# A change to a kernel

A Trainium2 kernel in Tile for eight cores. Each change is traced through the code before it is run; then its result is given, and at the end why.

## The inputs

From the reference program:

~~~python
D_MODEL = 2048
BATCH = 1
SEQ = 256
DEPTH = 2
N_HEADS = 8
HEAD_DIM = 128
ATTN_W = N_HEADS * HEAD_DIM
CONV_CH = D_MODEL // 2
CONV_K = 31
FFN_HIDDEN = ((8 * D_MODEL // 3 + 255) // 256) * 256
PLE_DIM = 256
Q_BLOCK = 128
EPS = 1e-6
IN_COLS = 2 * CONV_CH + 3 * ATTN_W + N_HEADS + 2 * D_MODEL
NEG_INF = -1e30
kernel_name = "hybrid_conformer_fox_gated_trunk"
_drawn_inputs = setup_float32
def setup_float32(seed: int = 0) -> dict:
    key = jax.random.key(0)
    ks = jax.random.split(key, 20)
    f32 = jnp.float32
    def w(k, shape, fan_in):
        return jax.random.normal(k, shape, f32) * (fan_in ** -0.5)
    def gain(k, shape):
        return 1.0 + 0.02 * jax.random.normal(k, shape, f32)
    return {
        "x": jax.random.normal(ks[0], (BATCH, SEQ, D_MODEL), f32),
        "p": jax.random.normal(ks[1], (DEPTH, BATCH, SEQ, PLE_DIM), f32),
        "norm_mix_g": gain(ks[2], (DEPTH, D_MODEL)),
        "w_in": w(ks[3], (DEPTH, D_MODEL, IN_COLS), D_MODEL),
        "b_forget": 2.0 + 0.1 * jax.random.normal(ks[4], (DEPTH, N_HEADS), f32),
        "conv_w": w(ks[5], (DEPTH, CONV_K, CONV_CH), CONV_K),
        "conv_b": 0.02 * jax.random.normal(ks[6], (DEPTH, CONV_CH), f32),
        "conv_ln_g": gain(ks[7], (DEPTH, CONV_CH)),
        "conv_ln_b": 0.02 * jax.random.normal(ks[8], (DEPTH, CONV_CH), f32),
        "w_conv_out": w(ks[9], (DEPTH, CONV_CH, D_MODEL), CONV_CH),
        "w_attn_out": w(ks[10], (DEPTH, ATTN_W, D_MODEL), ATTN_W),
        "w_out": w(ks[11], (DEPTH, D_MODEL, D_MODEL), D_MODEL),
        "norm_ffn_g": gain(ks[12], (DEPTH, D_MODEL)),
        "w_gate_up": w(ks[13], (DEPTH, D_MODEL, 2 * FFN_HIDDEN), D_MODEL),
        "w_down": w(ks[14], (DEPTH, FFN_HIDDEN, D_MODEL), FFN_HIDDEN),
        "norm_ple_g": gain(ks[15], (DEPTH, D_MODEL)),
        "w_ple_gate": w(ks[16], (DEPTH, D_MODEL, D_MODEL), D_MODEL),
        "w_ple_proj": w(ks[17], (DEPTH, PLE_DIM, D_MODEL), PLE_DIM),
        "final_g": gain(ks[18], (D_MODEL,)),
    }
def setup_float32(seed=0):
    import zlib
    import numpy as np
    out = dict(_drawn_inputs(seed))
    spreads = {}
    factors = {'norm_mix_g': 4.308,
     'b_forget': 3.949,
     'conv_b': 3.081,
     'conv_ln_g': 5.787,
     'conv_ln_b': 6.8,
     'norm_ffn_g': 3.315,
     'norm_ple_g': 8.0,
     'final_g': 2.844}
    for name, (base, spread) in spreads.items():
        noise = np.random.default_rng([zlib.crc32(name.encode()), seed]).standard_normal(out[name].shape)
        drawn = base * np.exp(spread * noise) if base else spread * noise
        out[name] = __import__('jax').numpy.asarray(drawn.astype(out[name].dtype))
    for name, factor in factors.items():
        out[name] = (out[name] * factor).astype(out[name].dtype)
    return out
def setup_inputs():
    return {k: jnp.asarray(v).astype(jnp.bfloat16) for k, v in setup_float32(0).items()}
~~~

## The kernel

This version passes the check below. Parts that the changes do not touch are left out, as marked.

~~~python
import concourse.bass as bass
from concourse import mybir
from concourse.masks import make_identity
BF = mybir.dt.bfloat16
HF = mybir.dt.float16
F32 = mybir.dt.float32
ALU = mybir.AluOpType
ACT = mybir.ActivationFunctionType
SH = ("core_a", "core_b", "hbm")
DEPTH, S, D, CH, K, HID = 2, 256, 2048, 1024, 31, 5632
EPS = 1e-6
HL = HID // 8
NT = 16
SCALE = 128 ** -0.5
def input_shard_spec():
    return {
        "b_forget": (None, SH),
        "conv_w": (None, None, SH),
        "conv_b": (None, SH),
        "conv_ln_g": (None, SH),
        "conv_ln_b": (None, SH),
        "w_conv_out": (None, None, SH),
        "w_attn_out": (None, None, SH),
        "w_out": (None, None, SH),
        "norm_ffn_g": (None, SH),
        "w_down": (None, None, SH),
        "norm_ple_g": (None, SH),
        "w_ple_gate": (None, None, SH),
        "w_ple_proj": (None, None, SH),
        "final_g": (SH,),
    }
def kernel(tc, ins, outs):
    nc = tc.nc
    out = outs[0]
    sp, act, dve, pool, pe = nc.sync, nc.scalar, nc.vector, nc.gpsimd, nc.tensor
    pid = nc.partition_id()
    from contextlib import ExitStack
    with ExitStack() as es:
        P = lambda name, bufs: es.enter_context(tc.sbuf_pool(name=name, bufs=bufs))
        cst, wp, ax, msg, tmp, sm = P("cst", 1), P("wp", 1), P("ax", 1), P("msg", 1), P("tmp", 1), P("sm", 2)
        zp = P("zp", 2)
        mmp = es.enter_context(tc.psum_pool(name="mmp", bufs=4))
        atp = es.enter_context(tc.psum_pool(name="atp", bufs=2))
        stp = es.enter_context(tc.psum_pool(name="stp", bufs=2))
        def PS(shape=(128, 512), dt=F32, pl=mmp, name="mm"):
            return pl.tile(list(shape), dt, name=name)
        s0 = ExitStack()
        s0.enter_context(tc.manual_schedule(engines={mybir.EngineType.PE, mybir.EngineType.DVE, mybir.EngineType.Activation}))
        big = lambda name, dt=BF: wp.tile([128, 2816], dt, name=name)
        X0 = [big("w_dn0", HF), big("w_dn1", HF)]
        xrt = [big("w_dn2"), big("w_dn3")]
        we = wp.tile([128, 4096], HF, name="w_E")
        xsc = [wp.tile([128, 2048], HF, name="w_B"), we[:, 0:2048]]
        xr = [t[:, 0:2048] for t in xrt]
        pr = we[:, 2048:3072].bitcast(BF).rearrange("p (l h c) -> p l h c", l=DEPTH, h=2)
        xo = xrt[1][:, 2048:2560].rearrange("p (h c) -> p h c", h=2)
        for h in range(2):
            for q in range(2):
                sp.dma_start(out=xr[h][:, q * 1024:(q + 1) * 1024], in_=ins["x"][0][h * 128:(h + 1) * 128, q * 1024:(q + 1) * 1024])
        vec = cst.tile([78, 128], BF, name="vec")
        bfr = cst.tile([128, DEPTH], BF, name="bfr")
        gfin = cst.tile([128, 256], BF, name="gfin")
        g0r = cst.tile([16, 128], BF, name="g0r")
        R_MIX1, R_FFN, R_PLE, R_CB, R_LG, R_LB, R_CW = 0, 2, 6, 10, 12, 14, 16
        act.dma_start(out=g0r[:], in_=ins["norm_mix_g"][0].rearrange("(t p) -> t p", p=128))
        def load_small():
            sp.dma_start(out=vec[R_CW:R_CW + 62, :], in_=ins["conv_w"][:, :, :].rearrange("l k c -> (l k) c"))
            sp.dma_start(out=vec[R_CB:R_CB + 2, :], in_=ins["conv_b"][:, :])
            sp.dma_start(out=vec[R_LG:R_LG + 2, :], in_=ins["conv_ln_g"][:, :])
            sp.dma_start(out=vec[R_LB:R_LB + 2, :], in_=ins["conv_ln_b"][:, :])
            sp.dma_start(out=vec[R_FFN:R_FFN + 4, :], in_=ins["norm_ffn_g"][:, :].rearrange("l (t p) -> (l t) p", p=128))
            sp.dma_start(out=vec[R_PLE:R_PLE + 4, :], in_=ins["norm_ple_g"][:, :].rearrange("l (t p) -> (l t) p", p=128))
            sp.dma_start(out=vec[R_MIX1:R_MIX1 + 2, :], in_=ins["norm_mix_g"][1][bass.ds(pid * 256, 256)].rearrange("(t p) -> t p", p=128))
            sp.dma_start(out=bfr[:], in_=ins["b_forget"][:, 0].partition_broadcast(128))
        mhalf = cst.tile([128, 1], F32, name="mhalf")
        pool.memset(mhalf[:], -0.5)
        scr = cst.tile([128, 1], F32, name="scr")
        act.activation(scr[:], mhalf[:], ACT.Square)
        identH = cst.tile([128, 128], HF, name="identH")
        make_identity(nc, identH[:])
        ident = cst.tile([128, 128], BF, name="ident")
        make_identity(nc, ident[:])
        Hf = [ax.tile([128, 6144], BF, name=f"Hd{h}") for h in range(2)]
        Xd = [ax.tile([128, 8, 2, 128], HF, name=f"Xd{h}") for h in range(2)]
        Yd = [ax.tile([128, 8, 2, 128], HF, name=f"Yd{h}") for h in range(2)]
        Ud = [Hf[h][:, 2048:3072].bitcast(HF).rearrange("p (r f) -> p r f", r=8) for h in range(2)]
        Od = [Hf[h][:, 3072:4096].bitcast(HF).rearrange("p (r f) -> p r f", r=8) for h in range(2)]
        Hd = [Hf[h][:, 0:6144].bitcast(HF).rearrange("p (r t f) -> p r t f", r=8, t=6) for h in range(2)]
        Fd = [Hf[h][:, 0:2064].rearrange("p (r f) -> p r f", r=8) for h in range(2)]
        XdB = [t[:].bitcast(BF) for t in Xd]
        YdB = [t[:].bitcast(BF) for t in Yd]
        STX = [ax.tile([8, 128], F32, name=f"STX{h}") for h in range(2)]
        STY = [ax.tile([8, 128], F32, name=f"STY{h}") for h in range(2)]
        STC = [ax.tile([8, 256], F32, name=f"STC{h}") for h in range(2)]
        NS = 70
# ... lines 96 to 98 left out
        identF = cst.tile([128, 128], F32, name="identF")
        make_identity(nc, identF[:])
        hident = cst.tile([128, 128], BF, name="hident")
        pool.tensor_scalar_mul(hident[:], ident[:], 0.5)
        one1 = cst.tile([128, 1], F32, name="one1")
        pool.memset(one1[:], 1.0)
        onesW = cst.tile([128, 128], BF, name="onesW")
        pool.memset(onesW[:], 1.0)
        onesB = cst.tile([128, 1], BF, name="onesB")
        pool.memset(onesB[:], 1.0)
        o8x = cst.tile([8, 1], F32, name="o8x")
        pool.memset(o8x[:], 1.0 / D)
        o8c = cst.tile([8, 1], F32, name="o8c")
        pool.memset(o8c[:], 1.0 / CH)
        upF = cst.tile([128, 128], BF, name="upF")
        pool.memset(upF[:], 1.0)
        pool.affine_select(out=upF[:], in_=upF[:], compare_op=ALU.is_ge, fill=0.0, base=0, pattern=[[1, 128]], channel_multiplier=-1)
        mneg = cst.tile([128, 128], BF, name="mneg")
        pool.memset(mneg[:], 0.0)
        pool.affine_select(out=mneg[:], in_=mneg[:], compare_op=ALU.is_ge, fill=-1e30, base=0, pattern=[[-1, 128]], channel_multiplier=1)
        ub = cst.tile([128, 32 + S], HF, name="ub")
        pool.memset(ub[:, 0:32], 0.0)
        rcs, rbs, xs, vvs = [None, None], [None, None], [None, None], [None, None]
        onesH = cst.tile([128, 1], HF, name="onesH")
        pool.memset(onesH[:], 1.0)
        for h in range(2):
            rcs[h] = one1[:]
            rb = zp.tile([128, 128], F32, name=f"rb{h}")
            pool.memset(rb[:], 0.5)
            rbs[h] = rb
        W = {}
        DEP = [3]
        inflight = []
        def wdma(o, i):
            d = sp.dma_start(out=o, in_=i)
            if len(inflight) >= DEP[0]:
                tc.add_manual_dep(d.ins, inflight[-DEP[0]].ins.name,
                                  mybir.DependencyInfo(mybir.DependencyClass.Sync, mybir.DependencyReason.DATA), reason="bounded load queue")
            inflight.append(d)
        def load(l, part):
            def dma(t, o, i):
                wdma(o, i)
            wi = ins["w_in"][l].rearrange("(k p) c -> p k c", p=128)
            def wcols(name, c0, n, cw=None, pieces=2):
                t = wp.tile([128, NT, cw or n], BF, name=f"w_{name}")
                W[name] = t
                kk = NT // pieces
                for q in range(pieces):
                    dma(t, t[:, q * kk:(q + 1) * kk, 0:n], wi[:, q * kk:(q + 1) * kk, bass.ds(c0, n)])
                return t
            if part == "vf":
                t = wcols("vf", 4096 + pid * 128, 128, 129)
                wdma(t[:, :, 128:129], wi[:, :, bass.ds(5120 + pid, 1)])
            if part == "glu":
                wcols("a", pid * 128, 128)
                wcols("g", 1024 + pid * 128, 128)
            if part == "qk":
                wcols("q", 2048 + pid * 128, 128)
                wcols("k", 3072 + pid * 128, 128)
            if part == "gc":
                wcols("gc", 5128 + pid * 256, 256)
            if part == "ga":
                wcols("ga", 7176 + pid * 256, 256)
            def rows(name, src, nk, pieces):
                t = wp.tile([128, nk, 256], BF, name=f"w_{name}")
                W[name] = t
                v = src.rearrange("(k p) c -> p k c", p=128)
                kk = nk // pieces
                for q in range(pieces):
                    dma(t, t[:, q * kk:(q + 1) * kk, :], v[:, q * kk:(q + 1) * kk, :])
            if part == "co":
                t = wp.tile([128, 16, 256], BF, name="w_ple")
                for nm, o, src in (("co", 0, "w_conv_out"), ("ao", 8, "w_attn_out")):
                    W[nm] = t[:, o:o + 8, :]
                    dma(t, t[:, o:o + 8, :], ins[src][l].rearrange("(k p) c -> p k c", p=128))
            if part == "out":
                rows("out", ins["w_out"][l], 16, 2)
            if part == "ple":
                rows("pp", ins["w_ple_proj"][l], 2, 1)
                rows("ple", ins["w_ple_gate"][l], 16, 2)
            if part == "gu":
                v = ins["w_gate_up"][l].rearrange("(k p) c -> p k c", p=128)
                for nm, segs in (("A", ((0, 384),)), ("C", ((HID, 384),)), ("B", ((384, 320), (HID + 640, 64))), ("E", ((HID + 384, 256),))):
                    n = sum(x[1] for x in segs)
                    t = wp.tile([128, NT, n], BF, name=f"w_{nm}")
                    W[nm] = t
                    for q in range(4):
                        o = 0
                        for c0, w in segs:
                            dma(t, t[:, q * 4:q * 4 + 4, o:o + w], v[:, q * 4:q * 4 + 4, bass.ds(pid * HL + c0, w)])
                            o += w
            if part == "down":
                v = ins["w_down"][l].rearrange("(r x) c -> r x c", x=HL)
                for rp in range(4):
                    t = wp.tile([128, 11, 256], BF, name=f"w_dn{rp}")
                    W[f"dn{rp}"] = t
                    for q in range(2):
                        r = rp * 2 + q
                        dma(t, t[:, q * 5:q * 5 + 5, :], v[r, 0:640, :].rearrange("(j p) c -> p j c", p=128))
                        dma(t, t[q * 64:q * 64 + 64, 10, :], v[r, 640:704, :])
            if part == "fin":
                sp.dma_start(out=gfin[:], in_=ins["final_g"][:].partition_broadcast(128))
        load(0, "gc")
        load_small()
        load(0, "glu")
        for part in ("vf", "qk", "ga"):
            load(0, part)
        sp.dma_start(out=xo, in_=ins["x"][0][:, bass.ds(pid * 256, 256)].rearrange("(h p) c -> p h c", p=128))
        sp.dma_start(out=pr, in_=ins["p"][:, 0].rearrange("l (h p) c -> p l h c", p=128))
        DEP[0] = 2
        load(0, "co")
        load(0, "out")
        tpa = PS((128, 16), BF, atp, "at")
        pe.transpose(tpa[:], g0r[:], ident[0:16, 0:16])
        g0 = cst.tile([128, 16], F32, name="g0")
        dve.tensor_copy(g0[:], tpa[:])
        def warm(n):
            ps = PS((128, 128), F32, stp, "st")
            for _ in range(n):
                pe.matmul(ps[:], lhsT=ident[:], rhs=ident[:], start=True, stop=True)
        warm(32)
        def squares(h):
            ss = sm.tile([128, 2], F32, name="ss")
            for q in range(2):
                act.activation(xsc[h][:, q * 1024:(q + 1) * 1024], xr[h][:, q * 1024:(q + 1) * 1024], ACT.Square, accum_out=ss[:, q:q + 1])
            v = sm.tile([128, 1], F32, name="vv")
            dve.tensor_tensor(out=v[:], in0=ss[:, 0:1], in1=ss[:, 1:2], op=ALU.add)
            dve.tensor_scalar(out=v[:], in0=v[:], scalar1=1.0 / D, scalar2=EPS, op0=ALU.mult, op1=ALU.add)
            rc = sm.tile([128, 1], F32, name="rc")
            pool.tensor_tensor(out=rc[:], in0=v[:], in1=mhalf[:], op=ALU.pow)
            return rc
        def scale(h, rc):
            for q in range(2):
                sl = slice(q * 1024, (q + 1) * 1024)
                if h == 0:
                    dve.tensor_scalar(out=xsc[h][:, sl], in0=xr[h][:, sl], scalar1=rc[:], scalar2=None, op0=ALU.mult)
                else:
                    act.activation(xsc[h][:, sl], xr[h][:, sl], ACT.Copy, scale=rc[:])
        def to_features(h):
            for q in range(2):
                ps = PS((128, 8, 128), HF, mmp, "mm")
                for j in range(8):
                    k = q * 8 + j
                    pe.transpose(ps[:, j, :], xsc[h][:, k * 128:(k + 1) * 128], identH[:])
                dve.tensor_tensor(out=X0[h][:, q * 1024:(q + 1) * 1024].rearrange("p (k f) -> p k f", f=128), in0=ps[:],
                                  in1=g0[:, 8 * q:8 * q + 8].unsqueeze(2).to_broadcast([128, 8, 128]), op=ALU.mult)
        ra = squares(0)
        scale(0, ra)
        rb_ = squares(1)
        to_features(0)
        scale(1, rb_)
        to_features(1)
        s0.close()
        es.enter_context(tc.manual_schedule(engines={mybir.EngineType.PE, mybir.EngineType.DVE, mybir.EngineType.Activation}))
        X0v = [t[:, 0:2048].rearrange("p (r t f) -> p r t f", r=8, t=2) for t in X0]
        bfc = cst.tile([128, DEPTH], F32, name="bfc")
        V = cst.tile([128, 78], F32, name="V")
        Vln = cst.tile([128, 4], F32, name="Vln")
        Dg = cst.tile([128, K, 128], BF, name="Dg")
        def build_diag(l, q0, q1, eng=dve):
            n = q1 - q0
            eng.tensor_tensor(out=Dg[:, q0:q1, :], in0=ident[:].unsqueeze(1).to_broadcast([128, n, 128]),
                              in1=V[:, R_CW + K * l + q0:R_CW + K * l + q1].unsqueeze(2).to_broadcast([128, n, 128]), op=ALU.mult)
        pT = cst.tile([128, DEPTH, 2, S], BF, name="pT")
        def prep_p(l):
            ps = PS((128, 2, S), BF, atp, "at")
            for h in range(2):
                for t in range(2):
                    pe.transpose(ps[:, t, h * 128:(h + 1) * 128], pr[:, l, h, t * 128:(t + 1) * 128], ident[:])
            act.copy(pT[:, l], ps[:])
        def prep_xo(h):
            ps = PS((128, 2, 128), BF, atp, "at")
            for t in range(2):
                pe.transpose(ps[:, t, :], xo[:, h, t * 128:(t + 1) * 128], ident[:])
            x0 = cst.tile([128, 2, 128], F32, name=f"xs{h}")
            act.copy(x0[:], ps[:])
            xs[h] = x0
        pend = []
        def defer(n, fn):
            pend.append([n, fn])
        def tick(n=1):
            for e in pend:
                e[0] -= n
            while True:
                ready = [e for e in pend if e[0] <= 0]
                if not ready:
# ... lines 285 to 288 left out
        def drain():
            while pend:
                tick()
        def send(dst, src, pat):
            s_ = next(sems)
            inc = cc.remote_dma_broadcast_einops(dst, src, remote_sem=s_, repeat=pat)
            return (s_, inc, dst)
        def recv(tok):
            s_, inc, dst = tok
            cc.wait_inc(s_, inc, acquire=[dst])
        def send_x(h, t, key, dst, std, gcol, scaled=False):
            if t == 0:
                xm[h] = msg.tile([128, 2, 128], HF if scaled else BF, name=f"mx{h}")
                xq[h] = tmp.tile([128, 2, 128], BF, name=f"sq{h}")
# ... lines 303 to 312 left out
            def stat():
# ... lines 314 to 316 left out
                row = msg.tile([1, 256], F32, name=f"row{h}")[:, 0:128]
# ... lines 318 to 320 left out
        def recv_stat(h, key, std, rescale=False):
# ... lines 322 to 324 left out
            v = sm.tile([128, 1], F32, name=f"vv{h}")
            dve.tensor_scalar(out=v[:], in0=ps[:], scalar1=EPS, scalar2=None, op0=ALU.add)
            rc = sm.tile([128, 1], F32, name=f"rc{h}")
            pool.tensor_tensor(out=rc[:], in0=v[:], in1=mhalf[:], op=ALU.pow)
            if rescale:
                r2 = sm.tile([128, 1], F32, name=f"rr{h}")
# ... lines 331 to 334 left out
        def split(c, n=1):
            hl = sm.tile([128, 2, n], BF, name=f"hl{n}")
            dve.tensor_copy(hl[:, 0, :], c)
            dve.tensor_tensor(out=hl[:, 1, :], in0=c, in1=hl[:, 0, :], op=ALU.subtract)
            return hl
        def bcast_row(h):
# ... lines 341 to 343 left out
            rb = zp.tile([128, 128], F32, name=f"rb{h}")
# ... lines 345 to 349 left out
        bc3 = lambda ap, n: ap.unsqueeze(1).to_broadcast([128, n, 128])
        def fm(ps, c0, w, X, n=128, tk=True, rx=None):
            if rx is None:
                for k in range(NT):
                    pe.matmul(ps[:, c0:c0 + n], lhsT=w(k), rhs=X[:, k // 2, k % 2, :], start=k == 0, stop=k == NT - 1)
            i = 0
            for t in range(2 if rx else 0):
                recv(rx[t])
                for r in range(8):
                    pe.matmul(ps[:, c0:c0 + n], lhsT=w(2 * r + t), rhs=X[:, r, t, :], start=i == 0, stop=i == NT - 1)
                    i += 1
            if tk:
                tick()
        def s1_vf(l, h, st):
            ps = PS()
            X = st["X"][h]
            for k in range(NT):
                pe.matmul(ps[:, 0:129], lhsT=X[:, k // 2, k % 2, :], rhs=W["vf"][:, k, :], start=k == 0, stop=k == NT - 1)
            tick()
            def evac():
                vt = tmp.tile([128, 128], HF, name=f"v{h}")
                dve.tensor_scalar(out=vt[:], in0=ps[:, 0:128], scalar1=rcs[h], scalar2=None, op0=ALU.mult)
                st["v"][h] = vt
                if h == 0:
                    st["z"] = sm.tile([128, 2], F32, name="z")
                z = st["z"]
                dve.tensor_scalar(out=z[:, h:h + 1], in0=ps[:, 128:129], scalar1=rcs[h], scalar2=bfc[:, l:l + 1], op0=ALU.mult, op1=ALU.add)
                if h == 0:
                    return
                defer(2 if l == 0 else 4, lnf)
            def lnf():
                z = st["z"]
                nz = sm.tile([128, 2], F32, name="nz")
                dve.scalar_tensor_tensor(out=nz[:], in0=z[:], scalar=-1.0, in1=z[:], op0=ALU.mult, op1=ALU.min)
                e = sm.tile([128, 2], F32, name="ee")
                act.activation(e[:], nz[:], ACT.Exp)
                L = sm.tile([128, 2], F32, name="LL")
                act.activation(L[:], e[:], ACT.Ln, bias=1.0)
                nl = sm.tile([128, 2], F32, name="nl")
                mx = sm.tile([128, 2], F32, name="mx0")
                dve.tensor_scalar(out=mx[:], in0=z[:], scalar1=-1.0, scalar2=0.0, op0=ALU.mult, op1=ALU.max)
                dve.tensor_tensor(out=nl[:], in0=mx[:], in1=L[:], op=ALU.add)
                nlh = tmp.tile([128, 2, 2], BF, name="nlh")
                dve.tensor_copy(nlh[:, 0, :], nl[:])
                dve.tensor_tensor(out=nlh[:, 1, :], in0=nl[:], in1=nlh[:, 0, :], op=ALU.subtract)
                st["nl"] = nlh
            return evac
        def s1_glu(l, h, st, rx=None):
            ps = PS()
            fm(ps, 0, lambda k: W["a"][:, k, :], st["X"][h], rx=rx)
            fm(ps, 128, lambda k: W["g"][:, k, :], st["X"][h])
            def evac():
                z = zp.tile([128, 2, 128], F32, name="z")
                dve.tensor_tensor(out=z[:], in0=ps[:, 0:256].rearrange("p (t f) -> p t f", f=128), in1=bc3(rbs[h][:], 2), op=ALU.mult)
                t = tmp.tile([128, 128], F32, name="tglu")
                act.activation(t[:], z[:, 1, :], ACT.Tanh)
                dve.scalar_tensor_tensor(out=ub[:, 32 + h * 128:160 + h * 128], in0=t[:], scalar=1.0, in1=z[:, 0, :], op0=ALU.add, op1=ALU.mult)
            return evac
        def s1_qk(l, h, st):
            ps = PS()
            fm(ps, 0, lambda k: W["q"][:, k, :], st["X"][h])
            fm(ps, 128, lambda k: W["k"][:, k, :], st["X"][h])
            if h == 0:
                st["k"] = tmp.tile([128, S], HF, name="kT")
            def evac():
                q = tmp.tile([128, 128], HF, name=f"qT{h}")
                dve.scalar_tensor_tensor(out=q[:], in0=ps[:, 0:128], scalar=2.0 * SCALE, in1=rbs[h][:], op0=ALU.mult, op1=ALU.mult)
                dve.scalar_tensor_tensor(out=st["k"][:, h * 128:(h + 1) * 128], in0=ps[:, 128:256], scalar=2.0, in1=rbs[h][:], op0=ALU.mult, op1=ALU.mult)
                st["q"][h] = q
            return evac
        def s1_gate(l, h, st, i):
            ps = PS()
            nm = ("gc", "ga")[i]
            for c in range(2):
                fm(ps, c * 128, lambda k: W[nm][:, k, c * 128:(c + 1) * 128], st["X"][h], tk=c == 0)
            if i == 0:
                st["tg"][h] = tmp.tile([128, 4, 128], HF, name=f"tg{h}")
            z = zp.tile([128, 2, 128], F32, name="z")
            dve.tensor_tensor(out=z[:], in0=ps[:, 0:256].rearrange("p (t f) -> p t f", f=128), in1=bc3(rbs[h][:], 2), op=ALU.mult)
            act.activation(st["tg"][h][:, 2 * i:2 * i + 2, :], z[:], ACT.Tanh)
            tick()
        def conv(l, h, st):
            ps = PS((128, 128), F32, atp, "at")
            for j in range(K):
                c0 = 2 + j + h * 128
                pe.matmul(ps[:], lhsT=Dg[:, j, :], rhs=ub[:, c0:c0 + 128], start=j == 0, stop=j == K - 1)
            u1 = zp.tile([128, 128], HF, name="u1")
            u2 = zp.tile([128, 128], BF, name="u2")
            cb = V[:, R_CB + l:R_CB + l + 1]
            act.activation(u1[:], ps[:], ACT.Identity, bias=cb)
            act.activation(u2[:], ps[:], ACT.Square, bias=cb)
            def stat():
                p2 = PS((1, 256), F32, stp, "st")
                pe.matmul(p2[:, 0:128], lhsT=onesH[:], rhs=u1[:], start=True, stop=True)
                pe.matmul(p2[:, 128:256], lhsT=onesB[:], rhs=u2[:], start=True, stop=True)
                row = msg.tile([1, 256], F32, name=f"row{h}")[:, :]
                dve.tensor_copy(row, p2[:])
                toks["c", h] = send(STC[h][:], row, "R p f -> S (R p) f")
                defer(3, ln1)
            def ln1():
                recv(toks["c", h])
                ps = PS((128, 2), F32, stp, "st")
                for i in range(2):
                    pe.matmul(ps[:, i:i + 1], lhsT=STC[h][:, i * 128:(i + 1) * 128], rhs=o8c[:], start=True, stop=True)
                mv = sm.tile([128, 2], F32, name="mv")
                dve.tensor_copy(mv[:], ps[:])
                nv = sm.tile([128, 1], F32, name="nv")
                dve.scalar_tensor_tensor(out=nv[:], in0=mv[:, 0:1], scalar=mv[:, 0:1], in1=mv[:, 1:2], op0=ALU.mult, op1=ALU.subtract)
                dve.tensor_scalar(out=nv[:], in0=nv[:], scalar1=-1.0, scalar2=0.0, op0=ALU.mult, op1=ALU.max)
                dve.tensor_scalar(out=nv[:], in0=nv[:], scalar1=EPS, scalar2=None, op0=ALU.add)
                rr = sm.tile([128, 2], F32, name="rr")
                pool.tensor_tensor(out=rr[:, 0:1], in0=nv[:], in1=mhalf[:], op=ALU.pow)
                dve.scalar_tensor_tensor(out=rr[:, 1:2], in0=mv[:, 0:1], scalar=-1.0, in1=rr[:, 0:1], op0=ALU.mult, op1=ALU.mult)
                rr = split(rr[:], 2)
                defer(2, lambda: ln2(rr))
            def ln2(rr):
                p2 = PS((128, 256), F32, stp, "st")
                for i in range(2):
                    for q in range(2):
                        pe.matmul(p2[:, i * 128:(i + 1) * 128], lhsT=rr[:, q, i:i + 1].to_broadcast([128, 128]), rhs=ident[:], start=q == 0, stop=q == 1)
                t1 = tmp.tile([128, 128], F32, name="cn1")
                dve.tensor_tensor(out=t1[:], in0=u1[:], in1=p2[:, 0:128], op=ALU.mult)
                dve.tensor_tensor(out=t1[:], in0=t1[:], in1=p2[:, 128:256], op=ALU.add)
                zh = tmp.tile([128, 128], F32, name="cn2")
                dve.tensor_scalar(out=zh[:], in0=t1[:], scalar1=Vln[:, l:l + 1], scalar2=Vln[:, 2 + l:3 + l], op0=ALU.mult, op1=ALU.add)
                t = tmp.tile([128, 128], F32, name="cn1")
                act.activation(t[:], zh[:], ACT.Tanh)
                m = msg.tile([128, 128], HF, name=f"mu{h}")
                dve.scalar_tensor_tensor(out=m[:], in0=t[:], scalar=1.0, in1=zh[:], op0=ALU.add, op1=ALU.mult)
                toks["u", h] = send(Ud[h], m[:], "R p f -> S p R f")
            defer(3, stat)
            tick(2)
        def attn(l, h, st):
            n = 128 * (h + 1)
            def score():
                if st["nl"] is None:
                    defer(1, score)
                    return
                ps = PS((128, 256), F32, atp, "at")
                mm = []
                mm.append((slice(0, n), st["q"][h][:], st["k"][:, 0:n]))
                mm.append((slice(n - 128, n), ident[:], mneg[:]))
                for q in range(2):
                    nlb = lambda i: st["nl"][:, q, i:i + 1].to_broadcast([128, 128])
                    mm.append((slice(0, 128), nlb(0), upF[:]))
                    if h == 1:
                        mm.append((slice(128, 256), nlb(0), onesW[:]))
                        mm.append((slice(128, 256), nlb(1), upF[:]))
                for i, (sl, a, b) in enumerate(mm):
                    pe.matmul(ps[:, sl], lhsT=a, rhs=b, start=i == 0, stop=i == len(mm) - 1, skip_group_check=True)
                nm = sm.tile([128, 1], F32, name="nm")
                dve.tensor_reduce(out=nm[:], in_=ps[:, 0:n], axis=mybir.AxisListType.X, op=ALU.max, negate=True)
                pr_ = tmp.tile([128, 256], F32, name="pp")
                se = sm.tile([128, 1], F32, name="se")
                act.activation(pr_[:, 0:n], ps[:, 0:n], ACT.Exp, bias=nm[:], accum_out=se[:])
                ri = sm.tile([128, 1], F32, name="ri")
                dve.reciprocal(ri[:], se[:])
                pb = tmp.tile([128, 256], HF, name="pb")
                dve.tensor_scalar(out=pb[:, 0:n], in0=pr_[:, 0:n], scalar1=ri[:], scalar2=None, op0=ALU.mult)
                defer(2, lambda: tr(pb))
            def tr(pb):
                pt = PS((128, 2, 128), HF, atp, "at")
                for i in range(h + 1):
                    pe.transpose(pt[:, i, :], pb[:, i * 128:(i + 1) * 128], identH[:])
                pts = tmp.tile([128, 2, 128], HF, name="pts")
                act.copy(pts[:, 0:h + 1, :], pt[:, 0:h + 1, :])
                defer(1, lambda: pv(pts))
            def pv(pts):
                po = PS((128, 128), F32, atp, "at")
                for i in range(h + 1):
                    pe.matmul(po[:], lhsT=st["v"][i][:], rhs=pts[:, i, :], start=i == 0, stop=i == h)
                m = msg.tile([128, 128], HF, name=f"mo{h}")
                act.copy(m[:], po[:])
                toks["o", h] = send(Od[h], m[:], "R p f -> S p R f")
            defer(1 if l == 0 or h == 1 else 2, score)
        def s2(l, h, st):
            while ("u", h) not in toks or ("o", h) not in toks:
                tick()
            z = zp.tile([128, 4, 128], F32, name="z")
            m = msg.tile([128, 2, 128], HF, name=f"mm{h}")
            toks["m", h] = []
            tg = st["tg"][h].rearrange("p (i c) f -> p i c f", i=2)
            for c in range(2):
                ps = PS()
                for i, (nm, src, key) in enumerate((("co", Ud[h], "u"), ("ao", Od[h], "o"))):
                    if c == 0:
                        recv(toks.pop((key, h)))
                    for k in range(8):
                        pe.matmul(ps[:, i * 128:(i + 1) * 128], lhsT=W[nm][:, k, c * 128:(c + 1) * 128], rhs=src[:, k, :], start=k == 0, stop=k == 7)
                dve.scalar_tensor_tensor(out=z[:, c * 2:c * 2 + 2, :], in0=tg[:, :, c, :], scalar=1.0, in1=ps[:, 0:256].rearrange("p (i f) -> p i f", i=2), op0=ALU.add, op1=ALU.mult)
                dve.tensor_tensor(out=m[:, c, :], in0=z[:, c * 2, :], in1=z[:, c * 2 + 1, :], op=ALU.add)
                toks["m", h].append(send(Yd[h][:, :, c, :], m[:, c, :], "R p f -> S p R f"))
                tick()
        def s3(l, h):
            for c in range(2):
                ps = PS()
                fm(ps, c * 128, lambda k: W["out"][:, k, c * 128:(c + 1) * 128], Yd[h], tk=c == 0, rx=toks["m", h] if c == 0 else None)
                dve.scalar_tensor_tensor(out=xs[h][:, c, :], in0=ps[:, c * 128:(c + 1) * 128], scalar=0.5, in1=xs[h][:, c, :], op0=ALU.mult, op1=ALU.add)
                send_x(h, c, "x", XdB[h], STX[h], R_FFN + 2 * l)
        def s4(l, h):
            m = msg.tile([128, 6, 128], HF, name=f"mh{h}")
            toks["h", h] = []
            gw = lambda t: (lambda k: W["A"][:, k, t * 128:(t + 1) * 128]) if t < 3 else (lambda k: W["B"][:, k, (t - 3) * 128:(t - 2) * 128])
            uw = lambda t: (lambda k: W["C"][:, k, t * 128:(t + 1) * 128]) if t < 3 else (lambda k: W["E"][:, k, (t - 3) * 128:(t - 2) * 128])
            for c in range(3):
                ps = PS()
                z = zp.tile([128, 2, 2, 128], F32, name="z")
                tt = tmp.tile([128, 2, 128], F32, name="t256")
                for t in range(2):
                    j = 2 * c + t
                    if j == 5:
                        ps = PS()
                        fm(ps, 256, lambda k: W["B"][:, k, 256:384], XdB[h], tk=False)
                    else:
                        fm(ps, t * 256, gw(j), XdB[h], rx=toks["x", h] if j == 0 else None)
                        fm(ps, t * 256 + 128, uw(j), XdB[h], tk=j == 0)
                    if j == 0:
                        while ("sx", h) not in toks:
                            tick()
                        recv_stat(h, "x", STX[h])
                    if j == 1:
                        bcast_row(h)
                    if c == 2 and t == 0:
                        dve.tensor_tensor(out=z[:, 0], in0=ps[:, 0:256].rearrange("p (t f) -> p t f", f=128), in1=bc3(rbs[h][:], 2), op=ALU.mult)
                        act.activation(tt[:, 0], z[:, 0, 0, :], ACT.Tanh)
                        dve.scalar_tensor_tensor(out=tt[:, 0], in0=tt[:, 0], scalar=1.0, in1=z[:, 0, 0, :], op0=ALU.add, op1=ALU.mult)
                        dve.tensor_tensor(out=m[:, 4, :], in0=tt[:, 0], in1=z[:, 0, 1, :], op=ALU.mult)
                        toks["h", h].append(send(Hd[h][:, :, 4, :], m[:, 4, :], "R p f -> S p R f"))
                if c < 2:
                    dve.tensor_tensor(out=z[:].rearrange("p t i f -> p (t i) f"), in0=ps[:].rearrange("p (t f) -> p t f", f=128), in1=bc3(rbs[h][:], 4), op=ALU.mult)
                    act.activation(tt[:], z[:, :, 0, :], ACT.Tanh)
                    dve.scalar_tensor_tensor(out=tt[:], in0=tt[:], scalar=1.0, in1=z[:, :, 0, :], op0=ALU.add, op1=ALU.mult)
                    dve.tensor_tensor(out=m[:, 2 * c:2 * c + 2, :], in0=tt[:], in1=z[:, :, 1, :], op=ALU.mult)
                    toks["h", h].append(send(Hd[h][:, :, 2 * c:2 * c + 2, :], m[:, 2 * c:2 * c + 2, :], "R p t f -> S p R t f"))
                else:
                    dve.tensor_tensor(out=z[0:64, 1, 0, :], in0=ps[0:64, 256:384], in1=rbs[h][0:64, :], op=ALU.mult)
                    dve.tensor_tensor(out=z[0:64, 1, 1, :], in0=ps[64:128, 256:384], in1=rbs[h][64:128, :], op=ALU.mult)
                    act.activation(tt[0:64, 1], z[0:64, 1, 0, :], ACT.Tanh)
                    dve.scalar_tensor_tensor(out=tt[0:64, 1], in0=tt[0:64, 1], scalar=1.0, in1=z[0:64, 1, 0, :], op0=ALU.add, op1=ALU.mult)
                    dve.tensor_tensor(out=m[0:64, 5, :], in0=tt[0:64, 1], in1=z[0:64, 1, 1, :], op=ALU.mult)
                    toks["h", h].append(send(Hd[h][0:64, :, 5, :], m[0:64, 5, :], "R p f -> S p R f"))
                tick()
            toks.pop(("sx", h))
        def s5(l, h):
            pss = [PS(), PS()]
            HT = Hd[h].rearrange("p (a b) t f -> p a b t f", b=2)
            def part(js, c):
                ps = pss[c]
                for j in js:
# ... lines 599 to 619 left out
            if l == DEPTH - 1:
                def to_tok():
# ... lines 622 to 624 left out
                    xt = cst.tile([128, 256], F32, name=f"xt{h}")
# ... lines 626 to 628 left out
        def s6(l, h):
# ... lines 630 to 642 left out
            z = zp.tile([128, 2, 128], F32, name="z")
            t_ = tmp.tile([128, 2, 128], F32, name="t256")
# ... lines 645 to 651 left out
        def row_scale(h):
# ... lines 653 to 655 left out
            v = sm.tile([128, 1], F32, name=f"vv{h}")
            dve.tensor_scalar(out=v[:], in0=pc[:], scalar1=4.0, scalar2=4.0 * EPS, op0=ALU.mult, op1=ALU.add)
            rc = sm.tile([128, 1], F32, name=f"rc{h}")
            pool.tensor_tensor(out=rc[:], in0=v[:], in1=mhalf[:], op=ALU.pow)
            return rc
        def s6_last(l, h):
            ps = PS()
            p2 = PS((128, 256), F32, atp, "at")
            Y = YdB[h]
# ... lines 665 to 679 left out
            t_ = tmp.tile([128, 256], F32, name="t256")
# ... lines 681 to 683 left out
            ss = sm.tile([128, 1], F32, name="ss")
            sq = tmp.tile([128, 256], BF, name="sq0")
            act.activation(sq[:], t_[:], ACT.Square, accum_out=ss[:])
            m = msg.tile([128, 258], BF, name=f"mh{h}")
            dve.tensor_tensor(out=m[:, 0:256], in0=t_[:], in1=gfin[:], op=ALU.mult)
# ... lines 689 to 691 left out
        def final_recv(h):
            recv(toks["f", h])
            ss = sm.tile([128, 1], F32, name="ss")
            dve.tensor_reduce(out=ss[:], in_=Fd[h][:, :, 256:258], axis=mybir.AxisListType.XY, op=ALU.add)
            dve.tensor_scalar(out=ss[:], in0=ss[:], scalar1=1.0 / D, scalar2=EPS, op0=ALU.mult, op1=ALU.add)
            rc = sm.tile([128, 1], F32, name="rcf")
            pool.tensor_tensor(out=rc[:], in0=ss[:], in1=mhalf[:], op=ALU.pow)
            o = wp.tile([128, 8, 256], BF, name="w_a" if h else "w_g")
            dve.tensor_scalar(out=o[:, 0:6], in0=Fd[h][:, 0:6, 0:256], scalar1=rc[:], scalar2=None, op0=ALU.mult)
            act.activation(o[:, 6:8], Fd[h][:, 6:8, 0:256], ACT.Copy, scale=rc[:])
            sp.dma_start(out=out[0][h * 128:(h + 1) * 128, 0:1536], in_=o[:, 0:6].rearrange("p r f -> p (r f)"))
            act.dma_start(out=out[0][h * 128:(h + 1) * 128, 1536:2048], in_=o[:, 6:8].rearrange("p r f -> p (r f)"))
        for l in range(DEPTH):
            if l:
                for part in ("glu", "vf", "qk", "gc", "ga", "co", "out", "gu", "down"):
                    load(l, part)
            st = {"v": [None] * 2, "nl": None, "q": [None] * 2, "tg": [None] * 2, "X": X0v if l == 0 else [t[:] for t in Xd]}
            if l == 0:
                s1_gate(l, 0, st, 0)
                tpb = PS((128, 78), BF, atp, "at")
                pe.transpose(tpb[:], vec[:], ident[0:78, 0:78])
                dve.tensor_copy(V[:], tpb[:])
                dve.tensor_scalar(out=Vln[:], in0=V[:, R_LG:R_LG + 4], scalar1=0.5, scalar2=None, op0=ALU.mult)
                dve.tensor_copy(bfc[:], bfr[:])
                for q in range(16, K, 5):
                    build_diag(0, q, q + 5, pool)
                s1_gate(l, 1, st, 0)
                s1_glu(l, 0, st)()
                build_diag(0, 0, 8)
                s1_glu(l, 1, st)()
                build_diag(0, 8, 16)
                conv(l, 0, st)
                for h in range(2):
                    s1_vf(l, h, st)()
                conv(l, 1, st)
                for h in range(2):
                    s1_qk(l, h, st)()
                    attn(l, h, st)
                prep_xo(0)
                prep_xo(1)
                for part in ("gu", "down"):
                    load(0, part)
                s1_gate(l, 0, st, 1)
            else:
                for h in range(2):
                    e1 = s1_glu(l, h, st, toks["x", h])
                    while ("sx", h) not in toks:
                        tick()
                    recv_stat(h, "x", STX[h], rescale=True)
# ... lines 741 to 747 left out
                    s1_qk(l, h, st)()
                    conv(l, h, st)
                    if h == 1:
                        attn(l, 1, st)
                    s1_gate(l, h, st, 0)
                s1_gate(l, 0, st, 1)
            s2(l, 0, st)
            s1_gate(l, 1, st, 1)
# ... lines 756 to 778 left out
~~~

## The check

Each version is built for the chip and then run in the instruction-level simulator with its race detector on. The run must end, and the outputs must be finite and agree with the reference within bounds. A version can fail by a data race, a semaphore race, a deadlock, NaN or inf, wrong values, a read of memory that it has not written, or a refusal by the build. The simulator fills memory that was never written with NaN and refuses most reads of bytes that still belong to an earlier tile. Tile gives a tile its slot at its first write; tiles of one tag take their slots in the order in which the code first writes them, while other ready work may be reordered; a deadlock over slots is found when the kernel is built.

## Change 1, to the kernel above

~~~diff
--- before.py
+++ after.py
@@ -45,27 +45,28 @@
         def PS(shape=(128, 512), dt=F32, pl=mmp, name="mm"):
             return pl.tile(list(shape), dt, name=name)
         s0 = ExitStack()
-        s0.enter_context(tc.manual_schedule(engines={mybir.EngineType.PE, mybir.EngineType.DVE, mybir.EngineType.Activation}))
+        s0.enter_context(tc.manual_schedule(engines={mybir.EngineType.PE, mybir.EngineType.DVE, mybir.EngineType.Activation, mybir.EngineType.Pool}))
         big = lambda name, dt=BF: wp.tile([128, 2816], dt, name=name)
         X0 = [big("w_dn0", HF), big("w_dn1", HF)]
         xrt = [big("w_dn2"), big("w_dn3")]
-        we = wp.tile([128, 4096], HF, name="w_E")
-        xsc = [wp.tile([128, 2048], HF, name="w_B"), we[:, 0:2048]]
+        we = wp.tile([128, 10240], HF, name="w_B")
+        xsc = [we[:, 0:2048], we[:, 2048:4096]]
         xr = [t[:, 0:2048] for t in xrt]
-        pr = we[:, 2048:3072].bitcast(BF).rearrange("p (l h c) -> p l h c", l=DEPTH, h=2)
+        pr = we[:, 4096:5120].bitcast(BF).rearrange("p (l h c) -> p l h c", l=DEPTH, h=2)
         xo = xrt[1][:, 2048:2560].rearrange("p (h c) -> p h c", h=2)
         for h in range(2):
             for q in range(2):
                 sp.dma_start(out=xr[h][:, q * 1024:(q + 1) * 1024], in_=ins["x"][0][h * 128:(h + 1) * 128, q * 1024:(q + 1) * 1024])
-        vec = cst.tile([78, 128], BF, name="vec")
+        vec = cst.tile([14, 128], BF, name="vec")
+        cwr = cst.tile([64, 128], BF, name="cwr")
         bfr = cst.tile([128, DEPTH], BF, name="bfr")
         gfin = cst.tile([128, 256], BF, name="gfin")
         g0r = cst.tile([16, 128], BF, name="g0r")
-        R_MIX1, R_FFN, R_PLE, R_CB, R_LG, R_LB, R_CW = 0, 2, 6, 10, 12, 14, 16
+        R_MIX1, R_FFN, R_PLE, R_LG, R_LB, R_CW, R_CB = 0, 2, 6, 10, 12, 14, 76
         act.dma_start(out=g0r[:], in_=ins["norm_mix_g"][0].rearrange("(t p) -> t p", p=128))
+        act.dma_start(out=cwr[0:62, :], in_=ins["conv_w"][:, :, :].rearrange("l k c -> (l k) c"))
+        act.dma_start(out=cwr[62:64, :], in_=ins["conv_b"][:, :])
         def load_small():
-            sp.dma_start(out=vec[R_CW:R_CW + 62, :], in_=ins["conv_w"][:, :, :].rearrange("l k c -> (l k) c"))
-            sp.dma_start(out=vec[R_CB:R_CB + 2, :], in_=ins["conv_b"][:, :])
             sp.dma_start(out=vec[R_LG:R_LG + 2, :], in_=ins["conv_ln_g"][:, :])
             sp.dma_start(out=vec[R_LB:R_LB + 2, :], in_=ins["conv_ln_b"][:, :])
             sp.dma_start(out=vec[R_FFN:R_FFN + 4, :], in_=ins["norm_ffn_g"][:, :].rearrange("l (t p) -> (l t) p", p=128))
@@ -127,28 +128,32 @@
             pool.memset(rb[:], 0.5)
             rbs[h] = rb
         W = {}
-        DEP = [3]
+        PACE = [3.8]
         inflight = []
-        def wdma(o, i):
+        def wdma(o, i, us):
             d = sp.dma_start(out=o, in_=i)
-            if len(inflight) >= DEP[0]:
-                tc.add_manual_dep(d.ins, inflight[-DEP[0]].ins.name,
+            t, j = us, len(inflight) - 1
+            while j >= 0 and t < PACE[0]:
+                t += inflight[j][1]
+                j -= 1
+            if j >= 0:
+                tc.add_manual_dep(d.ins, inflight[j][0].ins.name,
                                   mybir.DependencyInfo(mybir.DependencyClass.Sync, mybir.DependencyReason.DATA), reason="bounded load queue")
-            inflight.append(d)
+            inflight.append((d, us))
         def load(l, part):
-            def dma(t, o, i):
-                wdma(o, i)
+            def dma(o, i, kb):
+                wdma(o, i, kb / 330.0)
             wi = ins["w_in"][l].rearrange("(k p) c -> p k c", p=128)
-            def wcols(name, c0, n, cw=None, pieces=2):
+            def wcols(name, c0, n, cw=None, pieces=4):
                 t = wp.tile([128, NT, cw or n], BF, name=f"w_{name}")
                 W[name] = t
                 kk = NT // pieces
                 for q in range(pieces):
-                    dma(t, t[:, q * kk:(q + 1) * kk, 0:n], wi[:, q * kk:(q + 1) * kk, bass.ds(c0, n)])
+                    dma(t[:, q * kk:(q + 1) * kk, 0:n], wi[:, q * kk:(q + 1) * kk, bass.ds(c0, n)], kk * 64)
                 return t
             if part == "vf":
                 t = wcols("vf", 4096 + pid * 128, 128, 129)
-                wdma(t[:, :, 128:129], wi[:, :, bass.ds(5120 + pid, 1)])
+                dma(t[:, :, 128:129], wi[:, :, bass.ds(5120 + pid, 1)], 290)
             if part == "glu":
                 wcols("a", pid * 128, 128)
                 wcols("g", 1024 + pid * 128, 128)
@@ -165,27 +170,28 @@
                 v = src.rearrange("(k p) c -> p k c", p=128)
                 kk = nk // pieces
                 for q in range(pieces):
-                    dma(t, t[:, q * kk:(q + 1) * kk, :], v[:, q * kk:(q + 1) * kk, :])
+                    dma(t[:, q * kk:(q + 1) * kk, :], v[:, q * kk:(q + 1) * kk, :], kk * 64)
             if part == "co":
                 t = wp.tile([128, 16, 256], BF, name="w_ple")
                 for nm, o, src in (("co", 0, "w_conv_out"), ("ao", 8, "w_attn_out")):
                     W[nm] = t[:, o:o + 8, :]
-                    dma(t, t[:, o:o + 8, :], ins[src][l].rearrange("(k p) c -> p k c", p=128))
+                    for q in range(2):
+                        dma(t[:, o + 4 * q:o + 4 * q + 4, :], ins[src][l].rearrange("(k p) c -> p k c", p=128)[:, 4 * q:4 * q + 4, :], 256)
             if part == "out":
-                rows("out", ins["w_out"][l], 16, 2)
+                rows("out", ins["w_out"][l], 16, 4)
             if part == "ple":
                 rows("pp", ins["w_ple_proj"][l], 2, 1)
-                rows("ple", ins["w_ple_gate"][l], 16, 2)
+                rows("ple", ins["w_ple_gate"][l], 16, 4)
             if part == "gu":
                 v = ins["w_gate_up"][l].rearrange("(k p) c -> p k c", p=128)
-                for nm, segs in (("A", ((0, 384),)), ("C", ((HID, 384),)), ("B", ((384, 320), (HID + 640, 64))), ("E", ((HID + 384, 256),))):
+                for nm, segs in (("A", ((0, 384),)), ("C", ((HID, 384),)), ("B", ((384, 320), (HID + 384, 320)))):
                     n = sum(x[1] for x in segs)
                     t = wp.tile([128, NT, n], BF, name=f"w_{nm}")
                     W[nm] = t
                     for q in range(4):
                         o = 0
                         for c0, w in segs:
-                            dma(t, t[:, q * 4:q * 4 + 4, o:o + w], v[:, q * 4:q * 4 + 4, bass.ds(pid * HL + c0, w)])
+                            dma(t[:, q * 4:q * 4 + 4, o:o + w], v[:, q * 4:q * 4 + 4, bass.ds(pid * HL + c0, w)], w)
                             o += w
             if part == "down":
                 v = ins["w_down"][l].rearrange("(r x) c -> r x c", x=HL)
@@ -194,24 +200,34 @@
                     W[f"dn{rp}"] = t
                     for q in range(2):
                         r = rp * 2 + q
-                        dma(t, t[:, q * 5:q * 5 + 5, :], v[r, 0:640, :].rearrange("(j p) c -> p j c", p=128))
-                        dma(t, t[q * 64:q * 64 + 64, 10, :], v[r, 640:704, :])
+                        dma(t[:, q * 5:q * 5 + 5, :], v[r, 0:640, :].rearrange("(j p) c -> p j c", p=128), 320)
+                        dma(t[q * 64:q * 64 + 64, 10, :], v[r, 640:704, :], 33)
             if part == "fin":
                 sp.dma_start(out=gfin[:], in_=ins["final_g"][:].partition_broadcast(128))
-        load(0, "gc")
+        load(0, "glu")
         load_small()
-        load(0, "glu")
-        for part in ("vf", "qk", "ga"):
+        for part in ("vf", "qk", "gc", "ga"):
             load(0, part)
         sp.dma_start(out=xo, in_=ins["x"][0][:, bass.ds(pid * 256, 256)].rearrange("(h p) c -> p h c", p=128))
         sp.dma_start(out=pr, in_=ins["p"][:, 0].rearrange("l (h p) c -> p l h c", p=128))
-        DEP[0] = 2
         load(0, "co")
         load(0, "out")
         tpa = PS((128, 16), BF, atp, "at")
         pe.transpose(tpa[:], g0r[:], ident[0:16, 0:16])
         g0 = cst.tile([128, 16], F32, name="g0")
         dve.tensor_copy(g0[:], tpa[:])
+        bfc = cst.tile([128, DEPTH], F32, name="bfc")
+        V = cst.tile([128, 78], F32, name="V")
+        Vln = cst.tile([128, 4], F32, name="Vln")
+        Dg = cst.tile([128, K, 128], BF, name="Dg")
+        def build_diag(l, q0, q1, eng=dve):
+            n = q1 - q0
+            eng.tensor_tensor(out=Dg[:, q0:q1, :], in0=ident[:].unsqueeze(1).to_broadcast([128, n, 128]),
+                              in1=V[:, R_CW + K * l + q0:R_CW + K * l + q1].unsqueeze(2).to_broadcast([128, n, 128]), op=ALU.mult)
+        tpc = PS((128, 64), BF, atp, "at")
+        pe.transpose(tpc[:], cwr[:], ident[0:64, 0:64])
+        dve.tensor_copy(V[:, R_CW:R_CW + 64], tpc[:])
+        build_diag(0, 0, 8)
         def warm(n):
             ps = PS((128, 128), F32, stp, "st")
             for _ in range(n):
@@ -248,17 +264,11 @@
         to_features(0)
         scale(1, rb_)
         to_features(1)
+        for q in range(16, K, 5):
+            build_diag(0, q, q + 5, pool)
         s0.close()
         es.enter_context(tc.manual_schedule(engines={mybir.EngineType.PE, mybir.EngineType.DVE, mybir.EngineType.Activation}))
         X0v = [t[:, 0:2048].rearrange("p (r t f) -> p r t f", r=8, t=2) for t in X0]
-        bfc = cst.tile([128, DEPTH], F32, name="bfc")
-        V = cst.tile([128, 78], F32, name="V")
-        Vln = cst.tile([128, 4], F32, name="Vln")
-        Dg = cst.tile([128, K, 128], BF, name="Dg")
-        def build_diag(l, q0, q1, eng=dve):
-            n = q1 - q0
-            eng.tensor_tensor(out=Dg[:, q0:q1, :], in0=ident[:].unsqueeze(1).to_broadcast([128, n, 128]),
-                              in1=V[:, R_CW + K * l + q0:R_CW + K * l + q1].unsqueeze(2).to_broadcast([128, n, 128]), op=ALU.mult)
         pT = cst.tile([128, DEPTH, 2, S], BF, name="pT")
         def prep_p(l):
             ps = PS((128, 2, S), BF, atp, "at")
@@ -550,7 +560,7 @@
             m = msg.tile([128, 6, 128], HF, name=f"mh{h}")
             toks["h", h] = []
             gw = lambda t: (lambda k: W["A"][:, k, t * 128:(t + 1) * 128]) if t < 3 else (lambda k: W["B"][:, k, (t - 3) * 128:(t - 2) * 128])
-            uw = lambda t: (lambda k: W["C"][:, k, t * 128:(t + 1) * 128]) if t < 3 else (lambda k: W["E"][:, k, (t - 3) * 128:(t - 2) * 128])
+            uw = lambda t: (lambda k: W["C"][:, k, t * 128:(t + 1) * 128]) if t < 3 else (lambda k: W["B"][:, k, 320 + (t - 3) * 128:320 + (t - 2) * 128])
             for c in range(3):
                 ps = PS()
                 z = zp.tile([128, 2, 2, 128], F32, name="z")
@@ -559,7 +569,7 @@
                     j = 2 * c + t
                     if j == 5:
                         ps = PS()
-                        fm(ps, 256, lambda k: W["B"][:, k, 256:384], XdB[h], tk=False)
+                        fm(ps, 256, lambda k: W["B"][:, k, :].rearrange("p (i c) -> p i c", i=2)[:, :, 256:320], XdB[h], tk=False)
                     else:
                         fm(ps, t * 256, gw(j), XdB[h], rx=toks["x", h] if j == 0 else None)
                         fm(ps, t * 256 + 128, uw(j), XdB[h], tk=j == 0)
@@ -707,26 +717,23 @@
                     load(l, part)
             st = {"v": [None] * 2, "nl": None, "q": [None] * 2, "tg": [None] * 2, "X": X0v if l == 0 else [t[:] for t in Xd]}
             if l == 0:
-                s1_gate(l, 0, st, 0)
-                tpb = PS((128, 78), BF, atp, "at")
-                pe.transpose(tpb[:], vec[:], ident[0:78, 0:78])
-                dve.tensor_copy(V[:], tpb[:])
+                s1_glu(l, 0, st)()
+                build_diag(0, 8, 16)
+                s1_glu(l, 1, st)()
+                conv(l, 0, st)
+                tpb = PS((128, 14), BF, atp, "at")
+                pe.transpose(tpb[:], vec[:], ident[0:14, 0:14])
+                dve.tensor_copy(V[:, 0:14], tpb[:])
                 dve.tensor_scalar(out=Vln[:], in0=V[:, R_LG:R_LG + 4], scalar1=0.5, scalar2=None, op0=ALU.mult)
                 dve.tensor_copy(bfc[:], bfr[:])
-                for q in range(16, K, 5):
-                    build_diag(0, q, q + 5, pool)
-                s1_gate(l, 1, st, 0)
-                s1_glu(l, 0, st)()
-                build_diag(0, 0, 8)
-                s1_glu(l, 1, st)()
-                build_diag(0, 8, 16)
-                conv(l, 0, st)
                 for h in range(2):
                     s1_vf(l, h, st)()
                 conv(l, 1, st)
                 for h in range(2):
                     s1_qk(l, h, st)()
                     attn(l, h, st)
+                for h in range(2):
+                    s1_gate(l, h, st, 0)
                 prep_xo(0)
                 prep_xo(1)
                 for part in ("gu", "down"):
~~~

### Trace

1. Inventory, in the diff's order.
 - Pool joins the first manual block.
 - `we` becomes tag `w_B`, [128, 10240] HF. It holds `xsc[0]`, `xsc[1]` and `pr` (columns 4096:5120). Tag `w_E` goes.
 - `vec` shrinks to 14 rows. New `cwr` [64, 128] takes conv_w and conv_b by ACT-issued DMAs. The row constants are renumbered.
 - `wdma` paces by estimated time. Loads are cut into more pieces.
 - `B` becomes [128, 16, 640], holding gate and up tails.
 - `glu` loads first and `gc` later.
 - V, Dg and `build_diag` move into the first block, with a new PSUM tile `tpc` (tag `at`), DVE diagonals 0..7 there and Pool diagonals at its end.
 - `s4` reads up weights from `B`, with a 3-D slice at j == 5.
 - Layer 0 runs glu and conv first. The two `gc` gates follow `attn`.

2. Space. `w_B` was 16·384·2 = 12288 B and `w_E` 16·256·2 = 8192 B, together 20480. Now `we` is 10240·2 = 20480 and `B` is 16·640·2 = 20480. `cwr` adds 256 B per partition. The growth is small and lines are left out, so no full total is formed.

3. Does `we` fit its views? `xsc[0]` is 0:2048, `xsc[1]` 2048:4096, `pr` 4096:5120 = 1024 columns = 2·2·256 BF. They are disjoint. The `pr` DMA touches columns apart from those of the ACT squares and the DVE/ACT scale, and even an ordering taken over the whole tile would only follow the written order.

4. Could `B` now wait on something `E` did not? `B`'s first write needs `we` released, so after the last `prep_p`, whose calls are in left-out lines. Before, `E` waited for exactly that, and `E` preceded `down` in the load order. The first use of `E` was the up matmul at j = 3; the first use of `B` is the gate matmul at j = 3. `A` and `C` still load first and serve j = 0..2. Between the two j = 3 matmuls stands only the tick of `fm`. The printed lines put no `prep_p` there, so no cycle appears.

5. Column indices of `B`. Segment one is gate 384..703 at 0:320, segment two is up 384..703 at 320:640. Gate t = 3 reads 0:128, t = 4 reads 128:256. Up t = 3 reads 320:448, t = 4 reads 448:576. At j == 5, `"p (i c) -> p i c", i=2` gives c = 320, and 256:320 takes gate 640..703 then up 640..703, that is [128, 2, 64]. The output rows are gate on 0..63 and up on 64..127, as `ps[0:64, 256:384]` and `ps[64:128, 256:384]` expect.

6. Is a 3-D stationary operand legal? Partitions come from dim 0; the later dims are steps 320 and 1 along the partition, the form the Trainium skill's SBUF page allows. There are 2·64 = 128 columns, within the array. The Trainium skill's TensorE page describes fast weight load by one column step and does not say how a two-run pattern is handled. That stays a residual risk, not a finding.

7. Row constants. `cwr` rows 0..61 are conv_w, 62..63 conv_b. `dve.tensor_copy(V[:, R_CW:R_CW + 64], tpc[:])` fills V 14..77, so taps sit at 14 + 31l + j and the bias at 76 + l, equal to `R_CB`. `vec` rows: MIX1 0:2, FFN 2:6, PLE 6:10, LG 10:12, LB 12:14, all 14 written. `Vln` takes V 10:14, so index l is the gain and 2 + l the bias.

8. Shapes of the transpose: `cwr[:]` is 64 × 128, the identity `ident[0:64, 0:64]`, the output [128, 64] BF, an even count at unit step. PE writes PSUM and DVE reads it; Pool later reads only SBUF (`ident`, V). `ident` is made before it. All operands are legal.

9. Are all taps built before `conv(0,0)`? DVE writes 0..7 in the first block and 8..15 after the first glu. The Pool loop over 16, 21, 26 covers 16..30. All writes are before the conv reads in program order, and Tile tracks them.

10. Pool in written order: the memsets and masks, then `pow` for h = 0, `pow` for h = 1, then the three diagonals. Each `pow` waits on DVE sums; DVE stands behind `build_diag(0, 0, 8)`, which waits for the `cwr` DMA and for `ident`, made earlier on Pool. That DMA is issued on ACT before `scr`, so nothing waits on later Pool work. Lines 96 to 98 are left out and not judged.

11. Is `Vln` or `bfc` read before being written? `conv(0,0)` defers stat by 3 and ticks 2, leaving 1, so none of its deferred bodies runs there. `Vln` and `bfc` are written next, before `s1_vf`. `ln2` comes later still. The conv's own bias uses V 76, already there.

12. Deferred work, taking the partly left-out `tick` as subtracting and running ready entries. vf0 runs stat0; vf1 defers lnf by 2; conv1 runs ln1_0 and lnf; qk0 runs stat1 and ln2_0; qk1 runs score0 and ln1_1, leaving tr0 = 1, ln2_1 = 2. `attn` then adds score1 = 1. The old code had the same state, since the earlier gates met an empty list.

13. Next, `s1_gate(0,0)`: its first tick runs tr0, then score1, so `pb` of h = 0 is read before score1's `pb` is written, although tag `pb` has one slot. Its last tick runs pv0 and ln2_1. `s1_gate(1,0)` runs tr1, then pv1. The deferred bodies ran in the same order before, but tr1 and pv1 now come earlier, before `s2(0)`. `pts` of h = 0 is read by pv0 before tr1 writes the next. No one-slot cycle forms.

14. Tokens: u0 and o0 exist before `s2(0)`. The send order is the same on all cores. `tg0` and `tg1` are created at i = 0 before i = 1 writes them. An earlier o1 lands in `Od[1]`, apart from `Od[0]`. The later send into `Hd` still follows x receipts that need every core's `s2` and `s3`.

15. X0 lifetime: `dn0` waits for the readers of `X0[0]`, the last being `s1_gate(0,1)`, and `dn1` for those of `X0[1]`, the last being `s1_gate(1,1)`. The new gates are before both and before the `gu`, `down` loads in program order, so the release is unmoved.

16. Pacing: the first call has an empty list and no dependency. With 256/330 = 0.78 us pieces, t goes 0.78, 1.55, 2.33, 3.10, 3.88 and j lands four entries back from the last, so the fifth previous load is named. The target is always an earlier load, so edges point backwards. The largest piece, 384 KB units, is 1.16 us, never at 3.8 alone.

17. Pieces: NT // 4 = 4 for four trips covers k 0..15. `co` and `ao` each take rows o..o+3 and o+4..o+7. `pp` has 2 // 1 = 2. `vf` column 128 has its own DMA. Every byte read is written.

18. Weighing: no race, unwritten read, wrong index or wait cycle follows from the printed lines. The riskiest new access is the [128, 2, 64] weight slice at j == 5, closed for value by segments of 320 and 320 and for form by the partition rule. Next is `B` waiting on `pr`, closed by `E` having had the same wait at the same tile. The forecast is a pass, with left-out lines as the main doubt.

Verdict before the run: it passes the check (chance of passing: 82 in 100).

### Result

The version was refused by the build.

~~~text
AssertionError: matmul: the stationary operand (lhsT) lowers to [[10240, 128], [320, 2], [1, 64]], which must be a [K, M] pattern with exactly one free dimension (got 3 dims including the partition dim); slice or rearrange lhsT so its free dims merge (the compiler back end: "RHS AP can only have one free dimension")
~~~

## Trying a fix

The message refuses a stationary operand that lowers to `[[10240, 128], [320, 2], [1, 64]]`. A row of `B` is 16·640 = 10240 elements, and the other pairs are the j == 5 slice `rearrange("p (i c) -> p i c", i=2)[:, :, 256:320]`: two runs of 64 columns, 320 apart, so they cannot merge into the one free dimension allowed. The change set this off by storing the gate tail at 0:320 and the whole up tail at 320:640, which separates gate 640..703 from up 640..703. Step 6 had passed the form. The repair must put these two runs side by side inside the merged `B`, so the segment order is the place to mend. The up readers at t = 3 and 4 must shift with it. Every other printed weight slice has one column run.

~~~diff
--- before.py
+++ after.py
@@ -185,5 +185,5 @@
             if part == "gu":
                 v = ins["w_gate_up"][l].rearrange("(k p) c -> p k c", p=128)
-                for nm, segs in (("A", ((0, 384),)), ("C", ((HID, 384),)), ("B", ((384, 320), (HID + 384, 320)))):
+                for nm, segs in (("A", ((0, 384),)), ("C", ((HID, 384),)), ("B", ((384, 320), (HID + 640, 64), (HID + 384, 256)))):
                     n = sum(x[1] for x in segs)
                     t = wp.tile([128, NT, n], BF, name=f"w_{nm}")
@@ -561,5 +561,5 @@
             toks["h", h] = []
             gw = lambda t: (lambda k: W["A"][:, k, t * 128:(t + 1) * 128]) if t < 3 else (lambda k: W["B"][:, k, (t - 3) * 128:(t - 2) * 128])
-            uw = lambda t: (lambda k: W["C"][:, k, t * 128:(t + 1) * 128]) if t < 3 else (lambda k: W["B"][:, k, 320 + (t - 3) * 128:320 + (t - 2) * 128])
+            uw = lambda t: (lambda k: W["C"][:, k, t * 128:(t + 1) * 128]) if t < 3 else (lambda k: W["B"][:, k, 384 + (t - 3) * 128:384 + (t - 2) * 128])
             for c in range(3):
                 ps = PS()
@@ -570,5 +570,5 @@
                     if j == 5:
                         ps = PS()
-                        fm(ps, 256, lambda k: W["B"][:, k, :].rearrange("p (i c) -> p i c", i=2)[:, :, 256:320], XdB[h], tk=False)
+                        fm(ps, 256, lambda k: W["B"][:, k, 256:384], XdB[h], tk=False)
                     else:
                         fm(ps, t * 256, gw(j), XdB[h], rx=toks["x", h] if j == 0 else None)
~~~

`B` now holds gate 384..703 at 0:320, up 640..703 at 320:384 and up 384..639 at 384:640, in all 640 columns. The slice 256:384 is one run of 128, gate then up, and up t = 3 and 4 read 384:512 and 512:640. The size of `B` is unchanged. Each quarter gains one load, which `wdma` paces by backward edges only. A second fault in the space total, the slot waits or the reordered layer 0 may have been hidden by the early refusal; it is the main doubt. Chance of passing: 84 in 100.

The patched version passed the check.

The run confirms that the one-run slice ends the refusal and that no second fault shows in the check; the patched version was not run on a chip. The patch cures the fault for the check and keeps the merged `B`. It gives up only the two-segment load: `B` takes twelve DMAs instead of eight, as many as `B` and `E` took before the change. The two runs need not lie side by side for every repair: two 64-column matmuls into the row halves at j == 5 would be another place to mend, untried.

## Why change 1 failed

A plain `matmul` like this one (no `perf_mode=DoubleRow`) takes a stationary operand that lowers to a partition dim and exactly one free dim; the one-free-dim rule comes from the message. Two free dims, each longer than one element, merge only where the outer step equals the inner step times the inner count; with an inner step of 1, that is the length of the inner run. Before the change, the segments `(384, 320), (HID + 640, 64)` laid the two tails side by side, so `W["B"][:, k, 256:384]` was one run.

On a chip. The build refuses this version, so no program exists and nothing reaches a chip.

The trace in hindsight. Step 6 went wrong. It asked "Is a 3-D stationary operand legal?" and answered with "the form the Trainium skill's SBUF page allows". That page says where the partitions of any engine operand come from, which does not settle how many free dims a weight load may have. The general permission was taken as sufficient, and the doubt was left as "a residual risk, not a finding".

The printed diff pointed at the place: it replaced a plain column slice by a `rearrange`, and the steps 320 and 1 that step 6 itself wrote down do not merge over a run of 64. Step 18 named this slice the riskiest new access and still called it closed "for form by the partition rule". Step 5, which followed the columns to the output rows, holds, but it settles the values and not the form.

To carry over. When weight columns are repacked into a shared tile, write out the lowered pattern of every `lhsT` slice and check that its free dims merge into one; two runs whose outer step differs from the inner step times the inner count, such as 320 against 64 here, stay two dims and are refused at build.
